# A change to a kernel

A Trainium2 kernel in raw Bass. Each change is traced through the code before it is run; then its result is given, and at the end why.

## The inputs

From the reference program:

~~~python
D_MODEL = 1024
BATCH = 1
SEQ = 256
DEPTH = 2
N_MEM = 256
D_FF = 2816
EPS = 1e-6
GLA_HEADS = 4
GLA_DK = D_MODEL // 2 // GLA_HEADS
GLA_DV = D_MODEL // GLA_HEADS
GLA_GATE_RANK = 16
GLA_GATE_TAU = 16.0
GLA_CHUNK = 64
MLA_HEADS = 8
MLA_Q_RANK = 384
MLA_KV_RANK = 256
MLA_NOPE = 128
MLA_ROPE = 64
MLA_DV = 128
ROPE_BASE = 10000.0
Q_BLOCK = 128
MEM_HEADS = 4
MEM_DH = 128
MEM_Q_WIDTH = MEM_HEADS * MEM_DH
MIX_WIDTH = D_MODEL + MEM_Q_WIDTH
GLA_WIDTHS = (GLA_HEADS * GLA_DK, GLA_HEADS * GLA_DK, GLA_HEADS * GLA_DV,
              GLA_GATE_RANK, GLA_HEADS * GLA_DV, MEM_Q_WIDTH)
GLA_IN = sum(GLA_WIDTHS)
GLA_SPLITS = tuple(int(c) for c in np.cumsum(GLA_WIDTHS)[:-1])
MLA_WIDTHS = (MLA_Q_RANK, MLA_KV_RANK, MLA_ROPE, MEM_Q_WIDTH)
MLA_IN = sum(MLA_WIDTHS)
MLA_SPLITS = tuple(int(c) for c in np.cumsum(MLA_WIDTHS)[:-1])
N_GLA = (DEPTH + 1) // 2
N_MLA = DEPTH // 2
DEPTH_2 = 1
D_MIX = D_MODEL
D_LRU = D_MIX // 2
LRU_HEADS = 8
CONV_WIDTH = 4
LRU_C = 8.0
def setup_inputs(seed=0):
    out = dict(first_inputs(seed))
    for name, value in second_inputs(seed + 1).items():
        if name != "x":
            out[name + "_2"] = value
    return out
def setup_inputs(seed=0):
    import zlib
    import numpy as np
    out = dict(_drawn_inputs(seed))
    spreads = {}
    factors = {'ffn1_norm': 3.083,
     'ffn2_norm': 3.936,
     'mem_norm': 7.709,
     'memq_norm': 8.0,
     'memk_norm': 8.0,
     'gla_out_norm': 4.093,
     'mla_q_norm': 8.0,
     'mla_kv_norm': 8.0,
     'mla_qn_norm': 8.0,
     'mla_qr_norm': 8.0,
     'mla_kn_norm': 8.0,
     'mla_kr_norm': 8.0,
     'norm1_g_2': 4.01,
     'conv_b_2': 3.542,
     'lru_ba_f_2': 29.041,
     'lru_bx_f_2': 27.014,
     'lru_ba_b_2': 33.028,
     'lru_bx_b_2': 21.443,
     'norm2_g_2': 4.974,
     'normf_g_2': 22.856}
    for name, (base, spread) in spreads.items():
        noise = np.random.default_rng([zlib.crc32(name.encode()), seed]).standard_normal(out[name].shape)
        drawn = base * np.exp(spread * noise) if base else spread * noise
        out[name] = __import__('jax').numpy.asarray(drawn.astype(out[name].dtype))
    for name, factor in factors.items():
        out[name] = (out[name] * factor).astype(out[name].dtype)
    return out
~~~

## The kernel

This version passes the check below. Parts that the changes do not touch are left out, as marked.

~~~python
from contextlib import ExitStack
import concourse.bass as bass
from concourse import mybir
import numpy as np
ALU = mybir.AluOpType
ACT = mybir.ActivationFunctionType
AX = mybir.AxisListType
F32 = mybir.dt.float32
F32R = mybir.dt.float32r
BF16 = mybir.dt.bfloat16
I32 = mybir.dt.int32
P = 128
D = 1024
KD = D // P
T = 256
TT = T // P
FF = 2816
EPS = 1e-6
HALF = 512
CW = 256
NCH = FF // CW
N_EVEN, N_ODD = (NCH + 1) // 2, NCH // 2
NFFN = 4
GH, GDK, GDV, GRANK, GC = 4, 128, 256, 16, 64
# ... lines 25 to 28 left out
MEMW = EH * EDH
CAT = (D + MEMW) // P
DL = 512
CT = DL // P
# ... lines 33 to 38 stand in the diff
MIX_SLOTS = 4
NEG = -1.0e30
VROW = {}
def _pack(names):
# ... lines 43 to 51 left out
C_ID, C_ONES, C_BLK, C_ROT, C_CAUSAL, C_GMASK, C_IOTA, C_PIDX, C_EPS, C_MEAN = 0, 128, 256, 384, 512, 640, 768, 800, 801, 802
# ... lines 53 to 80 left out
def fourier_constants():
# ... lines 82 to 85 left out
    scale = 1.0 / np.sqrt(T * P)
# ... lines 87 to 89 left out
def program(nc, A, out):
    ctx = ExitStack()
    with ctx:
        def sem(name):
            return ctx.enter_context(nc.semaphore(name))
# ... lines 95 to 97 left out
        ARENA = 18304
        bulk, bulk_at = place("bulk", 10 * SLOT + ARENA)
# ... lines 100 to 102 left out
        wall = bulk[:, 0:12 * SLOT]
# ... lines 104 to 109 left out
        xT = words(KD * T).rearrange("p (k t) -> p k t", k=KD)
        xn = words(TT * D).rearrange("p (t d) -> p t d", t=TT)
        xnT = words(KD * T).rearrange("p (k t) -> p k t", k=KD)
        ffnbuf = words(4 * 2 * CW)
# ... lines 114 to 118 left out
        ident, ones = cst[:, C_ID:C_ID + P], cst[:, C_ONES:C_ONES + P]
# ... lines 120 to 122 left out
        iota, pidx, epsc = cst[:, C_IOTA:C_IOTA + CAP], cst[:, C_PIDX:C_PIDX + 1], cst[:, C_EPS:C_EPS + 1]
        vec = words(NVA + NVB)
        lam8 = words(8)
        small = words(256)
# ... lines 127 to 131 left out
        rcol = small[:, 28:30]
        rounded = {}
        def hi(ap):
            n = 1
            for d in ap.shape[1:]:
                n *= d
            at = (bulk_at if ap.tensor.name == bulk.name else keep_at) + 4 * ap.offset
            key = (at, n)
            if key not in rounded:
                rounded[key] = nc.alloc_sbuf_tensor_at(f"part{at}", [P, n], F32R, offset=at)
            return bass.AP(rounded[key], 0, [[n, P]] + [list(d) for d in ap.ap[1:]])
        def as32(ap):
            return hi(ap).bitcast(F32)
        zero_bf = ctx.enter_context(nc.sbuf_tensor("zero_bf", [1, HALF], BF16))
# ... lines 146 to 148 left out
        ps = ctx.enter_context(nc.psum_tensor("ps", [P, 8, HALF], F32))
        def bank(b):
            return ps[:, b, :]
        ybank = ps[:, 4:8, :].rearrange("p (t h) n -> p t h n", t=TT)
        def yT(k):
            return ps[:, 4 + k // 2, (k % 2) * T:(k % 2 + 1) * T]
# ... lines 155 to 162 stand in the diff
        mem_loaded = sem("mem_loaded")
        gate0_loaded = sem("gate0_loaded")
        alow_loaded = sem("alow_loaded")
        alow_high = sem("alow_high")
# ... lines 167 to 173 left out
        gain2_loaded = sem("gain2_loaded")
# ... lines 175 to 195 left out
        wout_used = sem("wout_used")
        tile_done = sem("tile_done")
        act_out = sem("act_out")
        dve_out = sem("dve_out")
# ... lines 200 to 209 left out
        r_done = sem("r_done")
# ... lines 211 to 242 left out
        upad = sem("upad")
        conv_done = sem("conv_done")
        l_exp = sem("l_exp")
        l_m2 = sem("l_m2")
# ... lines 247 to 262 stand in the diff
        es_done = sem("es_done")
        eh_done = sem("eh_done")
        tr_done = sem("tr_done")
        hT_ready = sem("hT_ready")
        peT_ready = sem("peT_ready")
# ... lines 268 to 271 left out
        order, where = [], {}
        count = {"act": 0, "dve": 0}
        def plan(name, bnk, eng):
            count[eng] += 1
            where[name] = (len(order), bnk, eng, count[eng])
            order.append(name)
        def done(name):
            return where[name][0] + 1
        def out_of(name):
            _, _, eng, n = where[name]
            return (act_out if eng == "act" else dve_out), n
        def tbank(name):
            return bank(where[name][1])
        alt = ["act", "dve"]
# ... lines 286 to 390 left out
            g += 1
        plan("lo", 0, "dve")
        plan("R7", 3, "act")
        for i in range(4):
# ... lines 395 to 402 stand in the diff
            prev[name] = seen.get(b)
            seen[b] = name
        WOUT = ((4, 5, 0, 1, 2, 3), (4, 5, 0, 1, 2, 3))
# ... lines 406 to 419 left out
        def mix_slot_free(eng, n):
            what, i = mix_slots[n]
            if what.startswith("wout"):
                i = (*WOUT, WOUT2)[int(what[-1])].index(i)
                eng.wait_ge(wout_used, (0, CAT // 2, CAT)[("wout0", "wout1", "wout2").index(what)] + i + 1)
# ... lines 425 to 440 left out
            eng.wait_ge(tile_done, done(task))
# ... lines 442 to 475 left out
        def view(off, n):
            assert off + n <= ARENA
            return arena[:, off:off + n]
        def flat(ap):
            return ap.rearrange("p a b -> p (a b)")
        def v3(off, a, b):
            return view(off, a * b).rearrange("p (a b) -> p a b", a=a)
# ... lines 483 to 513 left out
        qn_T, qr_T = v3(10752, MH, T), v3(12800, MH // 2, T)
        kn_T = v3(13824, MH, T)
        rope_t = view(17424, 2 * T)
        tmp = v3(16384, 2, HALF)
        mv_rows = ffnbuf.rearrange("p (t c) -> p t c", t=TT)
        mixT = v3(0, KD, T)
        la_, lb_ = v3(2048, CT, T), v3(3072, CT, T)
        hf, hb = v3(4096, CT, T), v3(5120, CT, T)
        lr, li = v3(6160, CT, T), v3(7184, CT, T)
        ul = view(8208, CT * 260).rearrange("p (c t) -> p c t", c=CT)
        conv = v3(9248, CT, T)
        gel = v3(10272, CT, T)
        four = v3(11296, CT, T)
# ... lines 527 to 551 stand in the diff
        block = ctx.enter_context(nc.Block())
        def after(eng, used, f, c):
            if isinstance(c, int) and c < 2 and f != 2:
# ... lines 555 to 568 left out
        def _(sp):
            def w8(w, c0, n):
                return w.rearrange("(k p) n -> p k n", p=P)[:, :, c0:c0 + n]
            def gu_loads(f, c, b):
# ... lines 573 to 575 left out
                if f % 2 and isinstance(c, int) and c == 1:
                    sp.wait_ge(wout_used, (3, CAT // 2 + 3)[f // 2])
                for i, w in enumerate((wg, wu)):
                    src = w.rearrange("(k p) n -> p k n", p=P)[:, :, bass.ds(c * CW, CW)]
                    landing = gate0_loaded if isinstance(c, int) and f == c == i == 0 else gu_ready[b]
                    sp.dma_start(slot(3 * b + i).rearrange("p (k n) -> p k n", k=KD), src).then_inc(landing, 16)
            def dn_load(f, c, b):
                wd = A[f"ffn{f % 2 + 1}_w_down"][f // 2]
                after(sp, dn_used, f, c)
                if f % 2 and isinstance(c, int) and c == 1:
                    sp.wait_ge(wout_used, (CAT // 2, CAT)[f // 2])
                src = wd.rearrange("(j p) n -> p j n", p=P)[:, bass.ds(c * 2, 2), :]
                sp.dma_start(slot(3 * b + 2).rearrange("p (j n) -> p j n", j=2), src).then_inc(dn_ready[b], 16)
# ... lines 589 to 591 left out
            def ffn_loads(f):
                p = PAR[f]
                if f == 0:
# ... lines 595 to 597 left out
                    sp.dma_start(mem_rows, A["mem"][0].rearrange("(t p) d -> p t d", p=P)).then_inc(mem_loaded, 16)
# ... lines 599 to 606 left out
            def mix_loads(n0, n1):
                for n in range(n0, n1):
# ... lines 609 to 613 left out
                    if what.startswith("memkv"):
                        dst, src = s.rearrange("p (k n) -> p k n", k=KD), w8(A["mem_w_kv"][int(what[-1])], i * CW, CW)
                    elif what == "gla":
                        dst, src = s.rearrange("p (k n) -> p k n", k=KD), w8(A["gla_w_in"][0], i, CW)
                    elif what == "mla":
                        dst, src = s.rearrange("p (k n) -> p k n", k=KD)[:, :, 0:i[1]], w8(A["mla_w_in"][0], i[0], i[1])
                        if i[1] < CW:
                            sp.dma_start(s.rearrange("p (k n) -> p k n", k=KD)[:, :, i[1]:CW],
                                         w8(A["mla_w_in"][0], i[0] + P, ROPE)).then_inc(mix_ready[n % MIX_SLOTS], 16)
                    elif what == "uq":
# ... lines 624 to 627 left out
                        for dst, c, width in parts[:-1]:
                            src = w8(A["mla_w_uq"][0], i * 384 + c, width)
                            sp.dma_start(dst, src).then_inc(mix_ready[n % MIX_SLOTS], 16)
                        dst, c, width = parts[-1]
                        src = w8(A["mla_w_uq"][0], i * 384 + c, width)
                    elif what == "ukv":
                        dst = s.rearrange("p (k n) -> p k n", k=2)
                        src = w8(A["mla_w_ukv"][0], i * D, D)
                    elif what == "win2":
                        dst, src = s.rearrange("p (k n) -> p k n", k=KD), w8(A["w_in_2"], i * CW, CW)
                    elif what == "wout2":
                        dst = s.rearrange("p (j n) -> p j n", j=2)
                        src = A["w_out_2"].rearrange("(c j p) n -> c p j n", p=P, j=2)[i]
                    else:
# ... lines 642 to 665 stand in the diff
            ffn_loads(0)
            mix_loads(0, NGLA)
            ffn_loads(1)
            ffn_loads(2)
            sp.dma_start(rope_t, A["rope"]).then_inc(rope_loaded, 16)
            mix_loads(NGLA, NMLA)
# ... lines 672 to 680 stand in the diff
            sp.wait_ge(stored, 16 * TT)
        GAINS = [("ffn1", 0), ("mix", 0), ("ffn2", 0), ("ffn1", 8), ("mix", 8), ("ffn2", 8), ("norm1", 0), ("norm2", 0)]
        SPLIT_AFTER = {}
# ... lines 684 to 688 left out
        def y_waits(n):
            last = {1: (dn_used, NCH), 2: (wout_used, CAT // 2), 3: (dn_used, 2 * NCH), 4: (dn_used, 3 * NCH),
                    5: (wout_used, CAT), 6: (dn_used, 4 * NCH), 7: (wout_used, CAT + KD // 2)}[n]
# ... lines 692 to 740 left out
        def _(pe):
            def begin(name):
                if prev[name] is not None:
                    pe.wait_ge(*out_of(prev[name]))
            def end(ins):
                ins.then_inc(tile_done, 1)
# ... lines 747 to 751 left out
            def zero_y():
                for b in range(4, 8):
                    pe.matmul(bank(b), zero_bf[0:1, 0:P], zero_bf[0:1, :], start=True, stop=False,
                              skip_group_check=True)
            def ffn(f):
# ... lines 757 to 762 left out
                def gate_up_first(b):
                    if f:
                        pe.wait_ge(gu_split, NCH * f * 2 + 2)
                    for k in range(KD if f else 0):
                        if k % 2 == 0:
                            fed(n, k // 2)
                        for j in range(2):
                            for i in range(2):
                                y = ps[:, 2 * b + j, i * T:(i + 1) * T]
                                for m, (w_, x_) in enumerate(terms(b, i, j, k)):
                                    ins = pe.matmul(y, w_, x_, start=(k == i == m == 0), stop=(k == KD - 1 and m == 2),
                                                    skip_group_check=True)
# ... lines 775 to 790 left out
                    mean_square(n, bank(4)).then_inc(rsum_done, 1)
# ... lines 792 to 890 left out
            def heads(kind, scores, values, between=None):
                tag, n, causal_, _, _, before = kind
                for i in range(n + 3):
# ... lines 894 to 909 left out
                    if i >= 3:
# ... lines 911 to 913 left out
                        for mt in range(TT):
                            q0 = P if causal_ and mt else 0
                            ins = pe.matmul(tbank(f"{tag}.pv{h}")[:, q0:T], values[:, mt, h * P:(h + 1) * P],
                                            pT[:, h % 2, mt * T + q0:(mt + 1) * T], start=(mt == 0), stop=(mt == 1),
                                            skip_group_check=True)
# ... lines 919 to 949 left out
            def project_out():
                for n, s in enumerate(WOUT2):
# ... lines 952 to 955 left out
                    for d in range(KD):
                        for j in range(2):
                            ins = pe.matmul(yT(d), w[:, j, d * P:(d + 1) * P], mixT[:, 2 * s + j, :],
                                            start=(n == 0 and d % 2 == j == 0), stop=(n == 3 and j == 1),
                                            skip_group_check=True)
# ... lines 961 to 1185 left out
            pe.wait_ge(*out_of("fb3"))
# ... lines 1187 to 1189 left out
            for k in range(KD):
                if k % 2 == 0:
                    pe.wait_ge(x_ready, 4 * 7 + k // 2 + 1)
                for t in range(TT):
                    ins = pe.matmul(tbank("lo")[:, t * NE:(t + 1) * NE], xT[:, k, t * P:(t + 1) * P], rw[:, k, :],
                                    start=(k == t == 0), stop=(k == KD - 1), skip_group_check=True)
            end(ins)
            begin("R7")
            pe.wait_ge(sum_done, 8)
            for t in range(TT):
                ins = pe.matmul(tbank("R7")[:, t:t + 1], sq[:, t * P:(t + 1) * P], mean[:, 0:1], start=(t == 0), stop=True,
                                skip_group_check=True)
            end(ins)
            for i in range(4):
                t, h = i // 2, i % 2
                begin(f"xr{i}")
                for k in range(4):
                    ins = pe.transpose(tbank(f"xr{i}")[:, k * P:(k + 1) * P], xT[:, 4 * h + k, t * P:(t + 1) * P], ident)
# ... lines 1208 to 1246 stand in the diff
                            ins = pe.matmul(ps[j * CAP:(j + 1) * CAP, half, :], xe[:, k, :],
                                            w[:, kk, j * HALF:(j + 1) * HALF], start=(k == 0), stop=(k == KD - 1))
                    ins.then_inc(moe_used, 1)
                pe.wait_ge(eh_done, e + 1)
                for b in range(4):
                    ins = pe.transpose(bank(0)[:, b * P:(b + 1) * P],
                                       ehid.rearrange("p (q b) -> p b q", b=4)[:, b, :], ident)
                ins.then_inc(tr_done, 1)
                pe.wait_ge(sge_ready, e + 1)
# ... lines 1256 to 1269 stand in the diff
                                            ehT[:, c * P + j * CAP:c * P + (j + 1) * CAP],
                                            w[:, c, h * HALF:(h + 1) * HALF], start=(j == 0), stop=(j == NJ - 1))
                    ins.then_inc(moe_used, 1)
                pe.wait_ge(peT_ready, e + 1)
                pe.wait_ge(eo_act, e + 1)
                pe.wait_ge(eo_dve, e + 1)
                for t in range(TT):
                    for h in range(2):
                        ins = pe.matmul(ybank[:, t, h, :], pe_T[:, t, :], eout[:, h, :], start=False, stop=False,
                                        skip_group_check=True)
# ... lines 1280 to 1288 stand in the diff
            def link(ins):
                chain[0] += 1
                ins.then_inc(act_chain, 1)
                act.wait_ge(act_chain, chain[0])
            def feed(n, late=True):
                gname, g0 = GAINS[n]
                for b in range(4):
                    act.wait_ge(x_ready, 4 * n + b + 1)
                    if late:
                        for k in (2 * b, 2 * b + 1):
                            ins = act.activation(hi(xnT)[:, k, :], xT[:, k, :], ACT.Copy, scale=vcol(gname, g0 + k))
# ... lines 1300 to 1304 left out
            def root(of):
                act.activation(rrow, of, ACT.Sqrt, bias=epsc).then_inc(r_root, 1)
# ... lines 1307 to 1313 left out
            def split_gu(f, c, b):
                gu_landed(act, f, c, b)
                after(act, gu_used, f, c)
                for i in range(2):
                    act.activation(hi(w_hi(f, b, i)), slot(3 * b + i), ACT.Copy).then_inc(gu_hi, 1)
            def split_dn(f, c, b):
                dn_landed(act, f, c, b)
                after(act, dn_used, f, c)
                act.activation(hi(w_hi(f, b, 2)), slot(3 * b + 2), ACT.Copy).then_inc(dn_hi, 1)
            def split_mix(key):
# ... lines 1324 to 1329 left out
                act.activation(hi(mix_hi_part(key)), mslot(key), ACT.Copy).then_inc(mix_hi, 1)
# ... lines 1331 to 1334 left out
            def split_cat(L, first, last):
                for s in WOUT[L][first:last]:
                    act.activation(hi(catT_hi)[:, 2 * s:2 * s + 2, :], catT[:, 2 * s:2 * s + 2, :],
                                   ACT.Copy).then_inc(cat_hi, 1)
            def ffn(f):
# ... lines 1340 to 1343 left out
                if f == 0:
                    act.wait_ge(mem_loaded, 16)
                    for t in range(TT):
                        act.activation(memT[:, 4 * t:4 * t + 4, :], mem_rows[:, t, :], ACT.Square,
                                       accum_out=small[:, 18 + t:19 + t]).then_inc(mem_ssq, 1)
# ... lines 1349 to 1351 left out
                if f == 0:
                    act.wait_ge(mem_ssq, 2)
                    act.activation(small[:, 18:20], small[:, 18:20], ACT.Sqrt, bias=epsc, scale=1.0 / D).then_inc(mem_ssq, 1)
# ... lines 1355 to 1377 left out
            def evac(name, dst, src=None, func=ACT.Copy, **kw):
                if where[name][2] != "act":
                    return
                act.wait_ge(tile_done, done(name))
                src = tbank(name)[:, 0:T] if src is None else src
                act.activation(dst, src, func, **kw).then_inc(act_out, 1)
            def mem_kv(L, n):
                for h in range(EH):
# ... lines 1386 to 1388 left out
                    if h == 2:
                        act.wait_ge(tile_done, done(f"R{n}"))
# ... lines 1391 to 1396 left out
            def piece_squares(name):
                i = piece_no[name]
                _, sq, _, vals, _, _ = pieces[i]
                if i >= 2:
                    act.wait_ge(tile_done, done(pieces[i - 2][0]))
# ... lines 1402 to 1412 left out
            def piece_root(name):
# ... lines 1414 to 1416 left out
                act.activation(rs[:, 0:n], rs[:, 0:n], ACT.Exp, scale=-0.5).then_inc(rs_done, 1)
# ... lines 1418 to 1427 left out
            def heads(kind, between={}):
                tag, n, causal_, _, at, before = kind
                for i in range(n + 2):
                    if (i, 0) in between:
                        between[i, 0]()
                    if i < n:
                        act.wait_ge(mx_done, before + i + 1)
                        for t in range(TT):
                            m = (t + 1) * P if causal_ else T
                            ins = act.activation(pp[:, i % 4, t, 0:m], tbank(f"{tag}.sc{i}")[:, t * T:t * T + m], ACT.Exp,
                                                 bias=stat(at, i, 2)[:, t:t + 1], scale=head_scale(causal_),
# ... lines 1439 to 1520 left out
            def gla_squares():
                for t in range(TT):
                    for h in range(GH):
# ... lines 1524 to 1526 left out
                        act.activation(gt1[:, h, :], o_rows[:, t, h * GDV:(h + 1) * GDV], ACT.Square,
                                       accum_out=small[:, 32 + 4 * t + h:33 + 4 * t + h]).then_inc(go_ssq, 1)
                act.wait_ge(go_ssq, TT * GH)
                act.activation(small[:, 32:40], small[:, 32:40], ACT.Sqrt, bias=epsc, scale=1.0 / GDV).then_inc(go_ssq, 1)
# ... lines 1531 to 1544 left out
            act.wait_ge(wout_used, 3)
# ... lines 1546 to 1601 left out
            act.wait_ge(wout_used, CAT // 2 + 1)
# ... lines 1603 to 1606 left out
            act.dma_start(fc, A["four"]).then_inc(four_loaded, 16)
            act.dma_start(rw, A["w_router_2"].rearrange("(k p) e -> p k e", p=P)).then_inc(router_loaded, 16)
            act.dma_start(gain2, A["norm2_g_2"].rearrange("(p k) -> p k", k=KD)).then_inc(gain2_loaded, 16)
            act.dma_start(normf, A["normf_g_2"].partition_broadcast(P)).then_inc(normf_loaded, 16)
# ... lines 1611 to 1630 left out
            for dr in range(2):
                r_, i_, a_, b_ = lru_bufs(dr)
                for i in range(CT):
                    ins = act.activation(r_[:, i, :], r_[:, i, :], ACT.Tanh, scale=lam8[:, 4 * dr + i:4 * dr + i + 1])
                ins.then_inc(l_exp, 1)
            for dr in range(2):
                r_, i_, a_, b_ = lru_bufs(dr)
                act.wait_ge(l_m2, dr + 1)
                act.activation(b_, b_, ACT.Sqrt, scale=-1.0).then_inc(l_root, 1)
            for i in range(CT):
                evac(f"fb{i}", mixT[:, CT + i, :])
            feed(7, late=False)
# ... lines 1643 to 1649 stand in the diff
                evac(f"xr{i}", x[:, i // 2, (i % 2) * HALF:(i % 2 + 1) * HALF], tbank(f"xr{i}"))
# ... lines 1651 to 1672 stand in the diff
                act.activation(xn[:, t, :], x[:, t, :], ACT.Square, accum_out=ssq).then_inc(ssq_done, 1)
                act.wait_ge(ssq_done, t + 1)
                act.activation(ssq, ssq, ACT.Sqrt, bias=epsc, scale=1.0 / D).then_inc(root_done, 1)
        @block.vector
        def _(dve):
# ... lines 1678 to 1707 left out
            def normed(n):
                inverse(n).then_inc(dve_out, 1)
                dve.wait_ge(*out_of(f"R{n}"))
                for b in range(4):
                    dve.tensor_tensor(xs[:, 2 * b:2 * b + 2, :], xT[:, 2 * b:2 * b + 2, :],
                                      rrow.unsqueeze(1).broadcast_to([P, 2, T]), ALU.mult).then_inc(xs_done, 1)
                for b in range(4):
                    low(n, b, xs)
            def split_gu(f, c, b):
                for i in range(2):
                    dve.wait_ge(gu_hi, (c + NCH * f) * 2 + i + 1)
                    dve.tensor_tensor(hi(slot(3 * b + i)), slot(3 * b + i), as32(w_hi(f, b, i)), ALU.subtract).then_inc(gu_split, 1)
            def split_dn(f, c, b):
                dve.wait_ge(dn_hi, c + NCH * f + 1)
                dve.tensor_tensor(hi(slot(3 * b + 2)), slot(3 * b + 2), as32(w_hi(f, b, 2)), ALU.subtract).then_inc(dn_split, 1)
# ... lines 1723 to 1730 left out
            def split_mix(key):
                dve.wait_ge(mix_hi, split_no[key] + 1)
                dve.tensor_tensor(hi(mslot(key)), mslot(key), as32(mix_hi_part(key)), ALU.subtract).then_inc(mix_split, 1)
# ... lines 1734 to 1737 left out
            def split_cat(L, first, last):
                for n in range(first, last):
                    s = WOUT[L][n]
                    dve.wait_ge(cat_hi, L * CAT // 2 + n + 1)
# ... lines 1742 to 1760 left out
            def ffn(f):
# ... lines 1762 to 1765 left out
                inverse(n).then_inc(r_done, 1)
                dve.wait_ge(r_done, f + 1)
                def chunk(c, b, gu=True, dn=True):
# ... lines 1769 to 1777 left out
                    dve.tensor_copy(hi(hid)[:, b], gate_sb[:, b]).then_inc(hid_hi, 1)
                    dve.wait_ge(hid_hi, c + NCH * f + 1)
                    dve.tensor_tensor(hi(hid_lo)[:, b], gate_sb[:, b], as32(hid)[:, b], ALU.subtract).then_inc(hid_ready, 1)
# ... lines 1781 to 1809 left out
            def evac(name, dst, src=None):
                if where[name][2] != "dve":
                    return
                dve.wait_ge(tile_done, done(name))
                dve.tensor_copy(dst, tbank(name)[:, 0:T] if src is None else src).then_inc(dve_out, 1)
# ... lines 1815 to 1834 left out
            def heads(kind, between={}):
                tag, n, causal_, cat0, at, before = kind
                for i in range(n + 3):
                    if i < n:
# ... lines 1839 to 1845 left out
                        else:
                            link(dve.tensor_reduce(stat(at, i, 0), bk.rearrange("p (a c) -> p a c", c=T), AX.X, ALU.max,
                                                   negate=True))
# ... lines 1849 to 1909 left out
            scale = float(GDK) ** -0.5
# ... lines 1911 to 1993 left out
            def squares(name):
                i = piece_no[name]
                _, sq_, _, vals, _, _ = pieces[i]
                for part in parts_of(name):
                    dve.wait_ge(*out_of(part))
                dve.wait_ge(tile_done, done(pieces[i - 2][0]))
# ... lines 2000 to 2017 left out
            def turn_k():
                dve.wait_ge(rope_loaded, 16)
                dve.wait_ge(tile_done, done("rkr"))
                dve.tensor_tensor(tmp[:, 0, 0:T], tbank("rkr")[:, 0:T], sin, ALU.mult).then_inc(dve_out, 1)
# ... lines 2022 to 2024 left out
            def turn_q(p):
# ... lines 2026 to 2028 left out
                dve.wait_ge(tile_done, done(f"rq{p}"))
                dve.tensor_tensor(tp, tbank(f"rq{p}").rearrange("p (h t) -> p h t", h=2),
                                  sin.unsqueeze(1).broadcast_to([P, 2, T]), ALU.mult).then_inc(dve_out, 1)
# ... lines 2032 to 2080 left out
            def scaled(name, dst):
                dve.wait_ge(tile_done, done(name))
                dve.tensor_tensor(dst, tbank(name)[:, 0:T], rrow, ALU.mult).then_inc(dve_out, 1)
            split_ahead(("win2", 0))
            dve.wait_ge(*out_of("R6"))
            dve.reciprocal(rrow, rrow).then_inc(r_done, 1)
            dve.wait_ge(r_done, NFFN + 1)
# ... lines 2088 to 2116 left out
            for dr in range(2):
# ... lines 2118 to 2121 left out
                link(dve.tensor_tensor(flat(b_), flat(b_), flat(i_), ALU.mult))
# ... lines 2123 to 2126 left out
                    ins = dve.tensor_tensor_scan(o, a1, b1, 0.0, ALU.mult, ALU.add)
                link(ins)
            link(dve.tensor_tensor(flat(hf), flat(hf), flat(hb), ALU.add))
            dve.wait_ge(gel_done, CT)
# ... lines 2131 to 2149 stand in the diff
            m8 = small[0:NE, 48:56]
            w_, src = work[0:NE, :], affT[0:NE, :]
            for r in range(CAP // 8):
                link(dve.max(m8, src))
                link(dve.match_replace(w_, m8, src, -1.0))
                src = w_
            link(dve.tensor_scalar(w_, w_, -1.0, None, ALU.is_equal))
# ... lines 2157 to 2194 stand in the diff
                root = small[:, 16 + t:17 + t]
                dve.wait_ge(root_done, t + 1)
                link(dve.reciprocal(root, root))
                dve.scalar_tensor_tensor(out=xn[:, t, :], in0=x[:, t, :], scalar=root, in1=normf,
                                         op0=ALU.mult, op1=ALU.mult).then_inc(out_done, 1)
        @block.gpsimd
        def _(pool):
            pool.memset(zero_bf[:, :], 0.0).then_inc(zero_ready, 1)
            chain = [0]
            def pool_link(ins):
                chain[0] += 1
                ins.then_inc(pool_chain, 1)
                pool.wait_ge(pool_chain, chain[0])
            def split_mix(key):
                pool.wait_ge(mix_hi, split_no[key] + 1)
                pool.wait_ge(mix_split, split_no[key])
                pool.tensor_tensor(hi(mslot(key)), mslot(key), as32(mix_hi_part(key)), ALU.subtract).then_inc(mix_split, 1)
# ... lines 2212 to 2216 left out
            def mem_gain(L):
# ... lines 2218 to 2221 left out
                pool.tensor_tensor(hi(memT), memT, as32(memH), ALU.subtract).then_inc(memT_done, 1)
# ... lines 2223 to 2228 left out
            pool.wait_ge(tile_done, done("mv0.11"))
# ... lines 2230 to 2237 left out
            pool.tensor_tensor(rv, rv, gout.unsqueeze(1).broadcast_to([P, TT * GH, GDV]), ALU.mult).then_inc(rg_done, 1)
# ... lines 2239 to 2248 left out
            for m, name in enumerate(("lru_wa_f_2", "lru_wx_f_2", "lru_wa_b_2", "lru_wx_b_2")):
                for h in range(2):
                    src = A[name].rearrange("(c h) i j -> h i c j", h=2)[h]
                    pool.dma_start(lw[64 * h:64 * (h + 1), m, :, 64 * h:64 * (h + 1)], src).then_inc(lw_loaded, 16)
# ... lines 2253 to 2256 left out
            for i in range(CT):
                pool.wait_ge(conv_done, i + 1)
            for dr in range(2):
                i_ = lru_bufs(dr)[1]
# ... lines 2261 to 2293 stand in the diff
    top = [rows(k) for k in ("ffn1_norm", "ffn2_norm", "mix_norm", "mem_norm", "norm1_g_2", "norm2_g_2", "gla_b_alpha",
                             "memq_norm", "memk_norm", "mla_q_norm", "mla_kv_norm", "mla_qn_norm", "mla_kn_norm")]
    top += [np.concatenate([v[k], v[k]], axis=1) for k in ("mla_kr_norm", "mla_qr_norm")]
    top += [rows("conv_w_2"), rows("conv_b_2")]
# ... lines 2298 to 2317 left out
    host.update(const=constants(), rope=rope_constants(), four=fourier_constants(), vecs=vectors(host))
# ... lines 2319 to 2327 left out
~~~

## The check

Each version is built for the chip and then run in the instruction-level simulator with its race detector on. The run must end, and the outputs must be finite and agree with the reference within bounds. A version can fail by a data race, a semaphore race, a deadlock, NaN or inf, wrong values, a read of memory that it has not written, or a refusal by the build. The simulator fills memory that was never written with NaN and refuses most reads of bytes that still belong to an earlier tile. The race detector takes semaphore waits and drains, with what follows from them, as order. Queue order serves between TensorE's matmuls and transposes, except in the row-tile case below; on another engine it does not order a compute instruction's write after an earlier compute instruction's read, whatever the distance. It also counts as data races, when nothing orders them, two engines on one PSUM bank and 32-partition quadrant, reads included; two matmuls from different row tiles of one tiling mode into one bank and quadrant; and two Pool instructions in which different Q7 cores both read or both write the same 16 partitions, the cores being counted from each operand's start partition. A wait on an engine's compute instruction covers its earlier compute instructions. Most reads of SBUF or PSUM bytes last written under another tensor's name are refused, padding included.

## Change 1, to the kernel above

~~~diff
--- before.py
+++ after.py
@@ -33,6 +33,7 @@
 CONV = 4
 LRU_C = 8.0
 NE, CAP, FE = 16, 32, 2048
+WIDES = 9
 NJ = P // CAP
 SLOT = 2048
 FFN_SLOTS = 6
@@ -155,8 +156,8 @@
         def slot(s):
             return wall[:, s * SLOT:(s + 1) * SLOT]
         def wide(b):
-            w = (1, 2, 0, 3, 4, 5)[b]
-            return wall[:, 2 * w * SLOT:2 * (w + 1) * SLOT]
+            w = (1, 2, 0, 8, 6, 7, 3, 4, 5)[b]
+            return bulk[:, 2 * w * SLOT:2 * (w + 1) * SLOT]
         ident_loaded = sem("ident_loaded")
         const_loaded = sem("const_loaded")
         x_loaded = [sem("x_loaded0"), sem("x_loaded1")]
@@ -247,16 +248,18 @@
         l_root = sem("l_root")
         l_ic = sem("l_ic")
         lru_out = sem("lru_out")
+        xn_full = sem("xn_full")
         xn_high = sem("xn_high")
         xn_low = sem("xn_low")
         r_max = sem("r_max")
         r_exp = sem("r_exp")
         r_aff = sem("r_aff")
         r_slot = sem("r_slot")
-        r_hot = sem("r_hot")
-        sg_ready = sem("sg_ready")
         ones_ready = sem("ones_ready")
-        moe_ready = [sem(f"moe_ready{i}") for i in range(6)]
+        slots_clear = sem("slots_clear")
+        onehot_ready = sem("onehot_ready")
+        gx_done = sem("gx_done")
+        moe_ready = [sem(f"moe_ready{i}") for i in range(WIDES)]
         moe_used = sem("moe_used")
         xe_ready = sem("xe_ready")
         sge_ready = sem("sge_ready")
@@ -395,8 +398,6 @@
             plan(f"xr{i}", 4 + i, "act")
         plan("aft", 1, "dve")
         plan("slt", 2, "dve")
-        for k in range(KD):
-            plan(f"gx{k}", k % 4, alt[k % 2])
         prev, seen = {}, {}
         for name in order:
             b = where[name][1]
@@ -527,25 +528,21 @@
         fab = view(12320, 8 * T).rearrange("p (i t c) -> p i t c", i=CT, t=TT)
         fc = view(14368, NFOUR)
         lw = view(16252, 16 * P).rearrange("p (m c n) -> p m c n", m=4, c=CT)
-        E0 = 2 * SLOT
-        XT = v3(E0, KD, NE * CAP)
-        SG = v3(E0 + 4096, TT, NE * CAP)
-        S1 = v3(E0 + 5120, TT, NE * CAP)
         xn_hi = memhat.rearrange("p k t -> p (k t)").rearrange("p (t d) -> p t d", t=TT)
-        xe = v3(E0 + 6144, KD, CAP)
-        sge = v3(E0 + 6400, TT, P)
-        pe_T = v3(E0 + 6656, TT, P)
-        esilu = view(E0 + 6912, HALF)
-        ehid = view(E0 + 7424, HALF)
-        ehT = view(E0 + 7936, HALF)
-        eout = v3(E0 + 8448, 2, HALF)
-        aff = v3(E0 + 9472, TT, NE)
-        affT = view(E0 + 9504, T)
-        work = view(E0 + 9760, T)
-        cums = view(E0 + 10016, T)
-        onesT = view(E0 + 10272, T)
+        esilu, ehid, ehT = [ffnbuf[:, i * HALF:(i + 1) * HALF] for i in range(3)]
+        xe = ffnbuf[:, 3 * HALF:3 * HALF + KD * CAP].rearrange("p (k s) -> p k s", k=KD)
+        eout = flat(xT)[:, 0:2 * HALF].rearrange("p (h n) -> p h n", h=2)
+        E0 = 8 * SLOT
+        aff = v3(E0, TT, NE + 1)
+        slot_rows = v3(E0 + 34, TT, NE + 1)
+        S1 = v3(E0 + 72, TT, CAP)
+        sge = v3(E0 + 136, TT, P)
+        pe_T = v3(E0 + 392, TT, P)
+        affT = view(E0 + 648, T)
+        work = view(E0 + 904, T)
+        cums = view(E0 + 1160, T)
+        onesT = view(E0 + 1416, T)
         rw = flat(memT)[:, 0:KD * NE].rearrange("p (k e) -> p k e", k=KD)
-        slot_rows = v3(E0 + 10656, TT, NE)
         normf = flat(memT)[:, KD * NE:KD * NE + D]
         gain2 = flat(memT)[:, KD * NE + D:KD * NE + D + KD]
         mem_rows = slot(8).rearrange("p (t d) -> p t d", t=TT)
@@ -642,24 +639,14 @@
                         dst = s.rearrange("p (j n) -> p j n", j=2)
                         src = A["w_out"][int(what[-1])].rearrange("(c j p) n -> c p j n", p=P, j=2)[i]
                     sp.dma_start(dst, src).then_inc(mix_ready[n % MIX_SLOTS], 16)
-            def expert_loads(e, first):
-                for i in range(12):
-                    b = i % 6
-                    if not first or i >= 6:
-                        sp.wait_ge(moe_used, 12 * e + i - 5)
-                    w = A[("w_gate_2", "w_up_2", "w_down_2")[i // 4]]
-                    w = w[bass.ds(e, 1)].rearrange("a k n -> (a k) n") if not isinstance(e, int) else w[e]
-                    if i < 8:
-                        src = w.rearrange("(p k) n -> p (k n)", p=P)[:, (i % 4) * 2 * SLOT:(i % 4 + 1) * 2 * SLOT]
-                    else:
-                        src = w.rearrange("(j p b) n -> j p (b n)", j=NJ, p=P)[i - 8]
-                    dst = wide(b)
-                    if first and i < 6:
-                        if i == 2:
-                            sp.wait_ge(tile_done, done("fo3"))
-                        if i == 3:
-                            sp.wait_ge(wout_used, CAT + KD // 2)
-                    sp.dma_start(dst, src).then_inc(moe_ready[b], 16)
+            def expert_load(e, i, n):
+                w = A[("w_gate_2", "w_up_2", "w_down_2")[i // 4]]
+                w = w[bass.ds(e, 1)].rearrange("a k n -> (a k) n") if not isinstance(e, int) else w[e]
+                if i < 8:
+                    src = w.rearrange("(p k) n -> p (k n)", p=P)[:, (i % 4) * 2 * SLOT:(i % 4 + 1) * 2 * SLOT]
+                else:
+                    src = w.rearrange("(j p b) n -> j p (b n)", j=NJ, p=P)[i - 8]
+                sp.dma_start(wide(n % WIDES), src).then_inc(moe_ready[n % WIDES], 16)
             sp.dma_start(ident, A["const"][:, C_ID:C_ID + P]).then_inc(ident_loaded, 16)
             for t in range(TT):
                 sp.dma_start(xn[:, t, :], A["x"][0][t * P:(t + 1) * P, :]).then_inc(x_loaded[t], 16)
@@ -672,9 +659,22 @@
             ffn_loads(3)
             mix_loads(NMLA, len(mix_slots))
             sp.wait_ge(dn_used, NFFN * NCH)
-            expert_loads(0, True)
-            with sp.Fori(1, NE) as e:
-                expert_loads(e, False)
+            for i in range(12):
+                if i == 2:
+                    sp.wait_ge(tile_done, done("fo3"))
+                if i == 3:
+                    sp.wait_ge(tile_done, done("fb3"))
+                if i == 4:
+                    sp.wait_ge(lru_out, 1)
+                if i == 6:
+                    sp.wait_ge(wout_used, CAT + KD // 2)
+                if i >= WIDES:
+                    sp.wait_ge(moe_used, i - WIDES + 1)
+                expert_load(0, i, i)
+            with sp.Fori(0, 5) as q:
+                for m in range(36):
+                    sp.wait_ge(moe_used, 36 * q + 12 + m - WIDES + 1)
+                    expert_load(3 * q + 1 + m // 12, m % 12, 12 + m)
             for t in range(TT):
                 sp.wait_ge(out_done, t + 1)
                 sp.dma_start(out[0][t * P:(t + 1) * P, :], xn[:, t, :]).then_inc(stored, 16)
@@ -1208,39 +1208,38 @@
                 end(ins)
             pe.wait_ge(r_aff, 1)
             for t in range(TT):
-                ins = pe.transpose(tbank("aft")[0:NE, t * P:(t + 1) * P], aff[:, t, :], ident)
+                ins = pe.transpose(tbank("aft")[0:NE, t * P:(t + 1) * P], aff[:, t, 0:NE], ident)
             end(ins)
+            for i in range(4):
+                pe.wait_ge(*out_of(f"xr{i}"))
+            zero_y()
             pe.wait_ge(r_slot, 1)
             for t in range(TT):
                 ins = pe.transpose(tbank("slt")[:, t * NE:(t + 1) * NE], cums[0:NE, t * P:(t + 1) * P],
                                    ident[0:NE, 0:NE])
             end(ins)
-            pe.wait_ge(r_hot, 1)
-            pe.wait_ge(xn_low, 2)
-            for k in range(KD):
-                begin(f"gx{k}")
-                for t in range(TT):
-                    for i, part in enumerate((xn_hi, xn)):
-                        of_k = hi(part)[:, t, :].rearrange("p (c k) -> p k c", k=KD)[:, k, :]
-                        ins = pe.matmul(tbank(f"gx{k}"), of_k, hi(S1)[:, t, :],
-                                        start=(t == 0 and i == 0), stop=(t == TT - 1 and i == 1))
-                end(ins)
-            pe.wait_ge(*out_of(f"gx{KD - 1}"))
-            pe.wait_ge(*out_of(f"gx{KD - 2}"))
-            for i in range(4):
-                pe.wait_ge(*out_of(f"xr{i}"))
-            zero_y()
-            def expert(e):
-                start = isinstance(e, int)
+            def gather(e):
+                pe.wait_ge(onehot_ready, e + 1)
+                for k in range(KD):
+                    for t in range(TT):
+                        for i, part in enumerate((xn_hi, xn)):
+                            of_k = hi(part)[:, t, :].rearrange("p (c k) -> p k c", k=KD)[:, k, :]
+                            ins = pe.matmul(bank(1)[:, T + k * CAP:T + (k + 1) * CAP], of_k, hi(S1)[:, t, :],
+                                            start=(k == t == i == 0), stop=(t == TT - 1 and i == 1), skip_group_check=True)
+                ins.then_inc(gx_done, 1)
+            def expert(e, n0, q):
+                def landed_wide(i):
+                    n = n0 + i
+                    pe.wait_ge(moe_ready[n % WIDES], 16 * (n // WIDES + 1) + (64 * q if q is not None else 0))
+                    return wide(n % WIDES)
                 pe.wait_ge(xe_ready, e + 1)
                 for i in range(8):
-                    b, half = i % 6, i // 4
-                    if i == 0 and not start:
+                    half = i // 4
+                    if i == 0 and q is not None:
                         pe.wait_ge(hT_ready, e)
-                    if i == 4 and not start:
+                    if i == 4 and q is not None:
                         pe.wait_ge(peT_ready, e)
-                    pe.wait_ge(moe_ready[b], 32 * e + 16 * (i // 6) + 16)
-                    w = wide(b).rearrange("p (k n) -> p k n", k=2)
+                    w = landed_wide(i).rearrange("p (k n) -> p k n", k=2)
                     for kk in range(2):
                         k = 2 * (i % 4) + kk
                         for j in range(NJ):
@@ -1256,14 +1255,14 @@
                 for t in range(TT):
                     ins = pe.transpose(bank(1)[:, t * P:(t + 1) * P], sge[:, t, :], ident)
                 ins.then_inc(tr_done, 1)
+                gather(e + 1)
                 pe.wait_ge(hT_ready, e + 1)
-                if not start:
+                if q is not None:
                     pe.wait_ge(eo_act, e)
                     pe.wait_ge(eo_dve, e)
                 for i in range(8, 12):
-                    b, j = i % 6, i - 8
-                    pe.wait_ge(moe_ready[b], 32 * e + 16 * (i // 6) + 16)
-                    w = wide(b).rearrange("p (c n) -> p c n", c=4)
+                    j = i - 8
+                    w = landed_wide(i).rearrange("p (c n) -> p c n", c=4)
                     for h in range(2):
                         for c in range(4):
                             ins = pe.matmul(ps[c * CAP:(c + 1) * CAP, 2 + h, :],
@@ -1280,9 +1279,12 @@
                     if t == 0:
                         ins.then_inc(y_done, 1)
                 ins.then_inc(cmb_done, 1)
-            expert(0)
-            with pe.Fori(1, NE) as e:
-                expert(e)
+            pe.wait_ge(xn_low, 2)
+            gather(0)
+            expert(0, 0, None)
+            with pe.Fori(0, 5) as q:
+                for r in range(3):
+                    expert(3 * q + 1 + r, 12 + 12 * r, q)
         @block.scalar
         def _(act):
             chain = [0]
@@ -1643,7 +1645,7 @@
             evac("R7", rcol, tbank("R7")[:, 0:TT], ACT.Sqrt, bias=epsc)
             act.wait_ge(r_max, 1)
             for t in range(TT):
-                ins = act.activation(aff[:, t, :], aff[:, t, :], ACT.Exp, bias=small[:, 40 + t:41 + t],
+                ins = act.activation(aff[:, t, 0:NE], aff[:, t, 0:NE], ACT.Exp, bias=small[:, 40 + t:41 + t],
                                      accum_out=small[:, 42 + t:43 + t])
             ins.then_inc(r_exp, 1)
             for i in range(4):
@@ -1651,22 +1653,21 @@
             act.wait_ge(r_done, NFFN + 2)
             for t in range(TT):
                 act.wait_ge(*out_of(f"xr{2 * t + 1}"))
-                act.activation(hi(xn_hi)[:, t, :], x[:, t, :], ACT.Copy, scale=rcol[:, t:t + 1]).then_inc(xn_high, 1)
-            act.wait_ge(gain2_loaded, 16)
-            for k in range(KD):
-                evac(f"gx{k}", XT[:, k, :], tbank(f"gx{k}"), scale=gain2[:, k:k + 1])
-            def expert(e):
+                act.activation(xn[:, t, :], x[:, t, :], ACT.Copy, scale=rcol[:, t:t + 1]).then_inc(xn_full, 1)
+                act.wait_ge(xn_full, t + 1)
+                act.activation(hi(xn_hi)[:, t, :], xn[:, t, :], ACT.Copy).then_inc(xn_high, 1)
+            def expert(e, first):
                 act.wait_ge(moe_used, 12 * e + 4)
                 act.activation(esilu, bank(0), ACT.Silu).then_inc(es_done, 1)
                 act.wait_ge(tr_done, 2 * e + 1)
                 act.activation(ehT, bank(0), ACT.Copy).then_inc(hT_ready, 1)
                 act.wait_ge(moe_used, 12 * e + 12)
-                if not isinstance(e, int):
+                if not first:
                     act.wait_ge(cmb_done, e)
                 act.activation(eout[:, 0, :], bank(2), ACT.Copy).then_inc(eo_act, 1)
-            expert(0)
+            expert(0, True)
             with act.Fori(1, NE) as e:
-                expert(e)
+                expert(e, False)
             for t in range(TT):
                 act.wait_ge(x_ready, 4 * 8 + t + 1)
                 ssq = small[:, 16 + t:17 + t]
@@ -2131,19 +2132,20 @@
             dve.tensor_tensor(flat(mixT[:, 0:CT, :]), flat(hf), flat(gel), ALU.mult).then_inc(lru_out, 1)
             for b in range(4):
                 take(7, b, 1.0)
+            dve.wait_ge(slots_clear, 1)
             dve.wait_ge(*out_of("R7"))
             dve.reciprocal(rcol, rcol).then_inc(r_done, 1)
             dve.wait_ge(r_done, NFFN + 2)
             dve.wait_ge(tile_done, done("lo"))
             for t in range(TT):
-                ins = dve.tensor_scalar(aff[:, t, :], tbank("lo")[:, t * NE:(t + 1) * NE], rcol[:, t:t + 1], None, ALU.mult)
+                ins = dve.tensor_scalar(aff[:, t, 0:NE], tbank("lo")[:, t * NE:(t + 1) * NE], rcol[:, t:t + 1], None, ALU.mult)
             ins.then_inc(dve_out, 1)
             dve.wait_ge(*out_of("lo"))
-            dve.tensor_reduce(small[:, 40:42], aff, AX.X, ALU.max, negate=True).then_inc(r_max, 1)
+            dve.tensor_reduce(small[:, 40:42], aff[:, :, 0:NE], AX.X, ALU.max, negate=True).then_inc(r_max, 1)
             dve.wait_ge(r_exp, 1)
             link(dve.reciprocal(small[:, 44:46], small[:, 42:44]))
             for t in range(TT):
-                ins = dve.tensor_scalar(aff[:, t, :], aff[:, t, :], small[:, 44 + t:45 + t], None, ALU.mult)
+                ins = dve.tensor_scalar(aff[:, t, 0:NE], aff[:, t, 0:NE], small[:, 44 + t:45 + t], None, ALU.mult)
             ins.then_inc(r_aff, 1)
             evac("aft", affT[0:NE, :], tbank("aft")[0:NE, 0:T])
             dve.wait_ge(*out_of("aft"))
@@ -2157,38 +2159,34 @@
             dve.wait_ge(ones_ready, 1)
             link(dve.tensor_tensor_scan(cums[0:NE, :], onesT[0:NE, :], w_, 0.0, ALU.mult, ALU.add))
             dve.tensor_tensor(cums[0:NE, :], cums[0:NE, :], w_, ALU.mult).then_inc(r_slot, 1)
-            evac("slt", flat(slot_rows), tbank("slt")[:, 0:TT * NE])
-            dve.wait_ge(*out_of("slt"))
-            for t in range(TT):
-                ins = dve.tensor_tensor(hi(S1)[:, t, :].rearrange("p (e s) -> p e s", s=CAP),
-                                        slot_rows[:, t, :].unsqueeze(2).broadcast_to([P, NE, CAP]),
-                                        iota.unsqueeze(1).broadcast_to([P, NE, CAP]), ALU.is_equal)
-            ins.then_inc(r_hot, 1)
-            dve.wait_ge(r_hot, 1)
-            for t in range(TT):
-                ins = dve.tensor_tensor(SG[:, t, :].rearrange("p (e s) -> p e s", s=CAP),
-                                        as32(S1)[:, t, :].rearrange("p (e s) -> p e s", s=CAP),
-                                        aff[:, t, :].unsqueeze(2).broadcast_to([P, NE, CAP]), ALU.mult)
-            ins.then_inc(sg_ready, 1)
-            dve.wait_ge(gain2_loaded, 16)
-            for k in range(KD):
-                name = f"gx{k}"
-                if where[name][2] == "dve":
-                    dve.wait_ge(tile_done, done(name))
-                    dve.tensor_scalar(XT[:, k, :], tbank(name), gain2[:, k:k + 1], None, ALU.mult).then_inc(dve_out, 1)
-            def expert(e):
+            evac("slt", slot_rows[:, :, 0:NE], tbank("slt")[:, 0:TT * NE].rearrange("p (t e) -> p t e", t=TT))
+            def tokens(e):
+                dve.wait_ge(gx_done, e + 1)
+                dve.tensor_tensor(xe, bank(1)[:, T:2 * T].rearrange("p (k s) -> p k s", k=KD),
+                                  gain2.unsqueeze(2).broadcast_to([P, KD, CAP]), ALU.mult).then_inc(xe_ready, 1)
+            def onehot(e):
+                dve.tensor_tensor(hi(S1), slot_rows[:, :, bass.ds(e, 1)].broadcast_to([P, TT, CAP]),
+                                  iota.unsqueeze(1).broadcast_to([P, TT, CAP]), ALU.is_equal).then_inc(onehot_ready, 1)
+            def expert(e, first):
+                dve.wait_ge(sge_ready, e + 1)
+                onehot(e + 1)
                 dve.wait_ge(moe_used, 12 * e + 8)
                 dve.wait_ge(es_done, e + 1)
                 dve.tensor_tensor(ehid, esilu, bank(1), ALU.mult).then_inc(eh_done, 1)
                 dve.wait_ge(tr_done, 2 * e + 2)
-                if not isinstance(e, int):
+                if not first:
                     dve.wait_ge(cmb_done, e)
                 dve.tensor_copy(flat(pe_T), bank(1)[:, 0:TT * P]).then_inc(peT_ready, 1)
+                tokens(e + 1)
                 dve.wait_ge(moe_used, 12 * e + 12)
                 dve.tensor_copy(eout[:, 1, :], bank(3)).then_inc(eo_dve, 1)
-            expert(0)
+            dve.wait_ge(*out_of("slt"))
+            onehot(0)
+            dve.wait_ge(gain2_loaded, 16)
+            tokens(0)
+            expert(0, True)
             with dve.Fori(1, NE) as e:
-                expert(e)
+                expert(e, False)
             add_rows(1.0, [(y_done, NE), (cmb_done, NE)])
             dve.wait_ge(normf_loaded, 16)
             for t in range(TT):
@@ -2261,33 +2259,26 @@
                 pool.wait_ge(*out_of(f"li{dr}3"))
                 pool.tensor_tensor(flat(i_), flat(i_), flat(conv), ALU.mult).then_inc(l_ic, 1)
             pool.wait_ge(router_loaded, 16)
+            pool.wait_ge(tile_done, done("li13"))
+            pool.memset(view(E0, 4 * (NE + 1)), 0.0).then_inc(slots_clear, 1)
             pool.tensor_tensor(rw, rw, vec[:, VROW["norm2"]:VROW["norm2"] + KD].unsqueeze(2).broadcast_to([P, KD, NE]),
                                ALU.mult).then_inc(rwg_done, 1)
             norm_sum(7)
             pool.memset(onesT, 1.0).then_inc(ones_ready, 1)
-            pool.wait_ge(r_done, NFFN + 2)
             for t in range(TT):
-                pool.wait_ge(*out_of(f"xr{2 * t + 1}"))
-                pool_link(pool.tensor_scalar(xn[:, t, :], x[:, t, :], rcol[:, t:t + 1], None, ALU.mult))
                 pool.wait_ge(xn_high, t + 1)
                 pool.tensor_tensor(hi(xn)[:, t, :], xn[:, t, :], as32(xn_hi)[:, t, :], ALU.subtract).then_inc(xn_low, 1)
-            def tokens(e):
-                pool.tensor_copy(xe, XT[:, :, bass.ds(e * CAP, CAP)]).then_inc(xe_ready, 1)
-            def hots(e):
+            def gates(e):
+                pool.wait_ge(onehot_ready, e + 1)
                 for t in range(TT):
-                    ins = pool.tensor_copy(sge[:, t, :].rearrange("p (j s) -> p j s", s=CAP),
-                                           SG[:, t, bass.ds(e * CAP, CAP)].unsqueeze(1).broadcast_to([P, NJ, CAP]))
+                    ins = pool.tensor_tensor(sge[:, t, :].rearrange("p (j s) -> p j s", s=CAP),
+                                             as32(S1)[:, t, :].unsqueeze(1).broadcast_to([P, NJ, CAP]),
+                                             aff[:, t, bass.ds(e, 1)].unsqueeze(2).broadcast_to([P, NJ, CAP]), ALU.mult)
                 ins.then_inc(sge_ready, 1)
-            pool.wait_ge(*out_of(f"gx{KD - 1}"))
-            pool.wait_ge(*out_of(f"gx{KD - 2}"))
-            tokens(0)
-            pool.wait_ge(sg_ready, 1)
-            hots(0)
-            with pool.Fori(1, NE) as e:
-                pool.wait_ge(moe_used, 12 * e - 4)
-                tokens(e)
+            gates(0)
+            with pool.Fori(1, NE + 1) as e:
                 pool.wait_ge(tr_done, 2 * e)
-                hots(e)
+                gates(e)
 def vectors(v):
     def rows(key):
         return v[key].reshape(-1, P)
~~~

### Trace

1. Hunks in order.
- `WIDES = 9`.
- `wide(b)`: map (1,2,0,8,6,7,3,4,5) into `bulk`, 4096 words each.
- Semaphores: adds `xn_full`, `slots_clear`, `onehot_ready`, `gx_done`, nine `moe_ready`; drops `r_hot`, `sg_ready`.
- Plans `gx0..7` dropped.
- Layout: `esilu`, `ehid`, `ehT`, `xe` move to `ffnbuf`; `eout` to `xT`; the rest at `E0 = 16384`; `aff`, `slot_rows` get a 17th column.
- SP: load n goes to `wide(n % 9)`; 12 loads, then 5×36.
- PE: `zero_y` earlier; `gather(e)` into bank 1 columns 256:512; 5×3 loop.
- ACT: writes `xn`, then `xn_hi`; `first` flag.
- DVE: `onehot`, `tokens`, wait on `slots_clear`.
- Pool: memset of 68 words at `E0`; `gates(e)` for e = 0..16.

2. Space. `bulk` has 20480 + 18304 = 38784 words; w=8 ends at 36864. `onesT` ends at 16384 + 1416 + 256 = 18056 ≤ 18304. The definition of `arena` is left out; the name `10 * SLOT + ARENA` puts it at word 20480. Then w=5,6,7,8 are arena 0:4096, 4096:8192, 8192:12288, 12288:16384, all below `E0`. `ffnbuf` use is 1536 + 256 ≤ 2048.

3. First loads over live arena data.
- i=3, w=8: covers `four`'s tail, `fab`, `fc`, the head of `lw`; waits `done("fb3")`. TensorE matmuls complete in program order, and `li13` is taken as earlier than `fb3` (plan lines left out).
- i=4, w=6: `hf`, `hb`, `lr`, most of `li`; waits `lru_out`, DVE's last read of `hf`.
- i=5, w=7: `ul`, `conv`, `gel`, `four`. SP has passed both waits. Pool's reads of `conv` raise `l_ic`; DVE's wait on it is left out.
- i=6..8, w=3,4,5: mix slots and `mixT`, after `wout_used ≥ 10`.
Every region has a matching wait in print.

4. Ring counts. Load n waits `moe_used ≥ n − 8`, the release of load n−9 on the same buffer: n=9 needs 1; q=0, m=0 needs 4; q=4, m=35 (n=191) needs 183 of 192. PE's threshold for global N = 36q + n is 16(N//9 + 1) = 16(n//9 + 1) + 64q, as coded. For q=4, n=47: 96 + 256 = 352 = 16·22, and 191//9 = 21. Each semaphore has one DMA in flight, because the next load follows PE's consumption.

5. Deadlock and counts. `onehot(e+1)` needs `sge_ready ≥ e+1`; `gates(e)` needs `tr_done ≥ 2e` and `onehot_ready ≥ e+1`; `gather(e+1)` needs `onehot_ready ≥ e+2`; `tokens(e+1)` needs `gx_done ≥ e+2`. Each is raised earlier in the chain. Final values: `onehot_ready`, `gx_done`, `xe_ready`, `sge_ready` all 17; `tr_done` 32, which `gates(16)` needs. No cycle forms.

6. `S1` writers and readers. `onehot(1)` overwrites what `gather(0)` and `gates(0)` read: DVE waited `gx_done ≥ 1` in `tokens(0)` and `sge_ready ≥ 1`. Later trips repeat this through `tokens(e+1)` of the previous trip. `sge` is rewritten after `tr_done ≥ 2e`. `xe` is rewritten by `tokens(e+1)` after `moe_used ≥ 12e + 8`. All three close.

7. Column 16. The memset covers words 0:68, which is `aff` (34) and `slot_rows` (34), so `onehot(16)` and `gates(16)` read written zeros. It overlaps the tail of `lw` (ends 18300), closed by `done("li13")`. DVE waits `slots_clear` before writing `aff`. `onesT` is set later on Pool, behind the same wait.

8. Bank 1 before the loop. `gather(0)` follows `onehot_ready ≥ 1`, so it follows DVE's `aft` evacuation and `slt`. `tokens(0)` reads after `gx_done ≥ 1`. PE's up matmuls (i=4, bank 1) come after `xe_ready ≥ 1`. Ordered.

9. Bank 1 inside `expert(e)`. Does anything separate `gather(e + 1)` from DVE's copy to `pe_T`? PE runs:
`ins = pe.transpose(bank(1)[:, t * P:(t + 1) * P], sge[:, t, :], ident)`, `ins.then_inc(tr_done, 1)`, `gather(e + 1)`.
DVE runs:
`dve.wait_ge(tr_done, 2 * e + 2)`, `dve.tensor_copy(flat(pe_T), bank(1)[:, 0:TT * P]).then_inc(peT_ready, 1)`.
For e=0: the transposes raise `tr_done` to 2, which frees DVE's read of bank 1 columns 0:256 on all 128 partitions. PE goes on to 32 matmuls into bank 1 columns 256:512, all 128 partitions. The only wait in `gather(1)` is `onehot_ready ≥ 2`, raised at the top of DVE's `expert(0)`, before the copy. DVE's `gx_done ≥ 2` wait sits in `tokens(1)`, after the copy. PE waits `peT_ready ≥ 1` only before the combine matmuls, after the gather. The hunk prints the transposes and `gather(e + 1)` adjacent, so no unseen line lies between them. For e>0 the extra `cmb_done ≥ e` belongs to the previous expert and orders nothing here. The Trainium skill, "PSUM — Partial Sum Buffer", states that two engines on one bank and quadrant collide even at disjoint columns, and the check counts that as a data race. The pair is unordered on every schedule, from expert 0 on.

10. Other bank 1 accesses. DVE's `ehid` read of the whole bank precedes `eh_done`, which PE waits on before its transposes. The next expert's up matmuls follow `xe_ready ≥ e+2` and `peT_ready`. `start=True` in `gather` clears bits only, so the transposed data stays, and later k slices overwrite on clear bits. Values would hold; only step 9 is open.

11. Earlier `zero_y`. Banks 4–7 are zeroed after the four `xr` evacuations; `slt` uses bank 2. No overlap with a reader.

12. ACT's `xn` write replaces Pool's. It waits `r_done ≥ 6` and `xr{2t+1}`, then `xn_full ≥ t+1` before re-reading. Pool's in-place subtract waits `xn_high ≥ t+1`, which covers both ACT instructions. Earlier users of `xn` are in lines left out.

13. `eout` in `xT`. First written after `moe_used ≥ 12`, which follows PE's `lo` and `xr` reads of `xT`; Pool's `norm_sum(7)` body is left out, but `R7` waits `sum_done ≥ 8`. DVE's `eout[:, 1, :]` write follows its `cmb_done ≥ e` wait. `ffnbuf` names: `esilu`, `ehid`, `ehT`, `xe` are each written as F32 before they are read.

14. Operand legality. `tokens` has one PSUM input. Pool touches SBUF only. `gather` uses the same F32R operands with 32 output columns instead of 512; the Trainium skill does not say a minimum for that. Register-offset `bass.ds(e, 1)` on DVE and Pool are element offsets inside the row. No printed rule is broken.

15. Weighing. Counts, space and first writes close, so deadlock, stale reads and wrong values are not indicated. A refusal at build is a small risk from step 14, and an earlier race from lines left out would be the same class. The certain fault is step 9: PE's `gather(1)` writes bank 1 while DVE's `pe_T` copy reads it with no order either way. The forecast is a data race by PSUM bank conflict in expert 0.

Verdict before the run: it fails with a data race (chance of passing: 4 in 100).

### Result

The version failed with a data race.

~~~text
PsumBankConflict: PSUM bank conflict (core 0): DVE READ(ps) and the earlier PE WRITE(ps) both use PSUM bank 1, partitions 0-31, and nothing orders them: the earlier instruction is PE instruction #9118 and engine DVE is only synchronized with PE instructions through #9098.
Prior Instruction I-7076 :  PE Matmult out=[dt.float32@ps_set+896:[[4096, 128], [1, 32]]] in=[dt.float32r@part164256_6941_set+32:[[64, 128], [1, 32]], dt.float32r@part179840_6943_set+1028:[[2048, 128], [8, 128]]] start_tensor_calc=False stop_tensor_calc=True tile_size=(128, 128) tile_position=(0, 0) 
Current Instruction I-10416 : DVE TensorCopy wait:S[tr_done]>=2 out=[dt.float32@bulk_set+37256:[[38784, 128], [1, 256]]] in=[dt.float32@ps_set+512:[[4096, 128], [1, 256]]]  update:S[peT_ready]++1
~~~

## Trying a fix

Step 9 found it: PE's write at ps+896 is bank 1 column 384, the k=4 slice of `gather(1)`; DVE's read at ps+512, waiting `tr_done>=2`, is the `pe_T` copy. The repair can put that copy before the gather; `peT_ready` already signals it.

~~~diff
--- before.py
+++ after.py
@@ -1256,4 +1256,5 @@
                     ins = pe.transpose(bank(1)[:, t * P:(t + 1) * P], sge[:, t, :], ident)
                 ins.then_inc(tr_done, 1)
+                pe.wait_ge(peT_ready, e + 1)
                 gather(e + 1)
                 pe.wait_ge(hT_ready, e + 1)
~~~

The copy raises `peT_ready` to e+1 before PE starts `gather(e + 1)`, so both bank 1 accesses are ordered for every expert. DVE reaches the copy with `tr_done` at 2e+2 and `cmb_done` at e, both raised by PE before the new wait, and `tokens(e + 1)` comes after the copy, so no cycle forms. Counts and space stay as they were. What remains is a fault hidden behind the first, likely in the reused arena or the loops. Chance of passing: 84 in 100.

The patched version passed the check.

The run confirms that a wait on `peT_ready` before `gather(e + 1)` is enough for the check; the patched version was not run on a chip. It cures the fault: the copy ends before the gather starts. It leaves PE's later `peT_ready` wait redundant. Mending DVE instead, with the copy waiting for `gx_done ≥ e + 2`, would also order the pair.

## Why change 1 failed

The deciding rule is in the Trainium skill, "PSUM — Partial Sum Buffer": two engines on one bank and quadrant collide even at disjoint columns. Before the change, the same copy was safe because PE next wrote bank 1 only after `pe.wait_ge(peT_ready, e)` in the following expert. By that page a chip would be harmed where the copy and the gather overlap in time, with a `PSUM_COLLISION` error, status 1004, and likely wrong values in `pe_T` (not run).

The trace in hindsight. Step 9 decided it and named the reported pair, in expert 0. One number is false: step 3's "after `wout_used ≥ 10`". The wait is `CAT + KD // 2`; each `WOUT` tuple holds `CAT // 2` = 6 entries, so it is 12 + 4 = 16. Step 7 misplaces the memset in the tail of `lw`: arena words 16384:16452 are words 132:200 of the 2048 that start at 16252, near its head. Step 2 guessed the arena at word 20480; the message confirms it, as `bulk_set+37256` = 20480 + 16384 + 392. Step 3's last sentence, that every region has a matching wait in print, is also false: by its own words DVE's wait on `l_ic`, which covers Pool's reads of `conv`, is left out. Steps 3, 12 and 13 rested partly on left-out lines, and step 14 left the 32-column F32R matmul open. The patched version passes, so none of these fails the build or the simulator; chip behaviour is not run.

To carry over. When a change packs a new matmul output into free columns of a PSUM bank, list every ScalarE and VectorE access to that bank and quadrant, and check that semaphore waits, with what follows from them, order it before or after each new matmul; disjoint columns do not separate them.
